# A change to a kernel

A Trainium2 kernel in Tile. Each change is traced through the code before it is run; then its result is given, and at the end why.

## The inputs

From the reference program:

~~~python
D_MODEL = 1024
BATCH = 1
SEQ = 1024
DEPTH = 1
N_Q_HEADS = 8
N_KV_HEADS = 2
HEAD_DIM = 64
Q_GROUP = N_Q_HEADS // N_KV_HEADS
ATTN_WIDTH = N_Q_HEADS * HEAD_DIM
KV_WIDTH = N_KV_HEADS * HEAD_DIM
WINDOW = 128
BLOCK = 128
N_BUCKETS = 32
MAX_DISTANCE = 128
NEG_INF = -1e30
SSM_WIDTH = D_MODEL // 2
SSM_GROUP = 16
SSM_GROUPS = SSM_WIDTH // SSM_GROUP
SSM_STATE = 64
DT_MIN = 1e-3
DT_MAX = 1e-1
N_BRANCHES = 2
D_FF = 4 * D_MODEL
IN_WIDTH = ATTN_WIDTH + 2 * KV_WIDTH + SSM_WIDTH + N_BRANCHES * D_MODEL
SPLITS = (ATTN_WIDTH, ATTN_WIDTH + KV_WIDTH, ATTN_WIDTH + 2 * KV_WIDTH,
          ATTN_WIDTH + 2 * KV_WIDTH + SSM_WIDTH, ATTN_WIDTH + 2 * KV_WIDTH + SSM_WIDTH + D_MODEL)
RMS_EPS = 1e-6
kernel_name = "hybrid_swa_sink_s5_gated_block"
_drawn_inputs = setup_inputs
def setup_inputs(seed: int = 0) -> dict:
    key = jax.random.key(seed)
    ks = jax.random.split(key, 24)
    f32 = jnp.float32
    nrm = lambda k, shape, scale: jax.random.normal(k, shape, f32) * scale
    n_idx = jnp.arange(SSM_STATE, dtype=f32)
    return {
        "x": jax.random.normal(ks[0], (BATCH, SEQ, D_MODEL), f32),
        "norm_mix_pre": 1.0 + nrm(ks[1], (DEPTH, D_MODEL), 0.05),
        "norm_mix_post": 1.0 + nrm(ks[2], (DEPTH, D_MODEL), 0.05),
        "norm_mlp_pre": 1.0 + nrm(ks[3], (DEPTH, D_MODEL), 0.05),
        "norm_mlp_post": 1.0 + nrm(ks[4], (DEPTH, D_MODEL), 0.05),
        "w_in": nrm(ks[5], (DEPTH, D_MODEL, IN_WIDTH), D_MODEL ** -0.5),
        "rel_bias": nrm(ks[6], (N_BUCKETS, N_Q_HEADS), 0.5),
        "sinks": nrm(ks[7], (DEPTH, N_Q_HEADS), 0.5),
        "lam_re": -0.5 + nrm(ks[8], (DEPTH, SSM_GROUPS, SSM_STATE), 0.02),
        "lam_im": math.pi * n_idx + nrm(ks[9], (DEPTH, SSM_GROUPS, SSM_STATE), 0.02),
        "log_dt": jax.random.uniform(ks[10], (DEPTH, SSM_GROUPS), f32,
                                     math.log(DT_MIN), math.log(DT_MAX)),
        "b_re": nrm(ks[11], (DEPTH, SSM_GROUPS, SSM_STATE, SSM_GROUP), SSM_GROUP ** -0.5),
        "b_im": nrm(ks[12], (DEPTH, SSM_GROUPS, SSM_STATE, SSM_GROUP), SSM_GROUP ** -0.5),
        "c_re": nrm(ks[13], (DEPTH, SSM_GROUPS, SSM_GROUP, SSM_STATE), SSM_STATE ** -0.5),
        "c_im": nrm(ks[14], (DEPTH, SSM_GROUPS, SSM_GROUP, SSM_STATE), SSM_STATE ** -0.5),
        "d_skip": nrm(ks[15], (DEPTH, SSM_WIDTH), 1.0),
        "w_glu": nrm(ks[16], (DEPTH, SSM_WIDTH, SSM_WIDTH), SSM_WIDTH ** -0.5),
        "w_attn_branch": nrm(ks[17], (DEPTH, ATTN_WIDTH, D_MODEL), ATTN_WIDTH ** -0.5),
        "w_ssm_branch": nrm(ks[18], (DEPTH, SSM_WIDTH, D_MODEL), SSM_WIDTH ** -0.5),
        "w_out": nrm(ks[19], (DEPTH, D_MODEL, D_MODEL), D_MODEL ** -0.5),
        "w_ff_in": nrm(ks[20], (DEPTH, D_MODEL, D_FF), D_MODEL ** -0.5),
        "w_ff_out": nrm(ks[21], (DEPTH, D_FF, D_MODEL), D_FF ** -0.5),
    }
def setup_inputs(seed=0):
    import zlib
    import numpy as np
    out = dict(_drawn_inputs(seed))
    spreads = {}
    factors = {'sinks': 23.348, 'lam_re': 64.0, 'b_re': 2.729, 'b_im': 2.8, 'c_re': 2.741, 'c_im': 2.772}
    for name, (base, spread) in spreads.items():
        noise = np.random.default_rng([zlib.crc32(name.encode()), seed]).standard_normal(out[name].shape)
        drawn = base * np.exp(spread * noise) if base else spread * noise
        out[name] = __import__('jax').numpy.asarray(drawn.astype(out[name].dtype))
    for name, factor in factors.items():
        out[name] = (out[name] * factor).astype(out[name].dtype)
    return out
~~~

## The kernel

This version passes the check below. Parts that the changes do not touch are left out, as marked.

~~~python
import itertools
import math
from contextlib import ExitStack
import concourse.bass as bass
from concourse import mybir
from concourse.masks import make_identity
F32 = mybir.dt.float32
F32R = mybir.dt.float32r
I32 = mybir.dt.int32
BF16 = mybir.dt.bfloat16
AF = mybir.ActivationFunctionType
ALU = mybir.AluOpType
D = 1024
L = 1024
P = 128
NH, NKV, DH, G = 8, 2, 64, 4
NBK = 32
SW = 512
EPS = 1e-6
C_Q, C_K, C_U, C_GA, C_GS = 0, 512, 768, 1280, 2304
NC = 16
TWO_PI = (6.28125, 1.9350051879882812e-3, 3.0199159795074593e-07)
W_OUT_PASSES = ((0, 1, 2), (3, 4, 5), (6, 7))
GELU_C = math.sqrt(2.0 / math.pi)
class Recorder:
    def __init__(self, ops, eng):
        self.ops, self.eng = ops, eng
    def __getattr__(self, name):
        return lambda *a, **k: self.ops.append(lambda: getattr(self.eng, name)(*a, **k))
class WeightQueue:
    RAW, HL = 2, 3
    def __init__(self, blk, raws):
        self.blk = blk
        self.raws = raws
        self.loaded = []
        self.n_load = 0
        self.in_use = 0
        self.ready = []
        self.pending = []
        self.live = 0
        self.ready_ring = 0
        self.halves = []
    def load(self, n=RAW):
        while self.in_use < n and self.n_load < len(self.raws):
            src, shape, own = self.raws[self.n_load]
            raw = self.blk.rawp.tile([P, 2048], F32, tag="raw", name="raw")
            n_pieces = src.shape[1] // 1024
            if self.n_load < 2:
# ... lines 49 to 51 left out
                self.load_half()
            else:
                self.blk.nc.sync.dma_start(out=raw[:, 0:n_pieces * 1024], in_=src)
            self.loaded.append((raw, [(i, shape, own[i]) for i in range(n_pieces)]))
            self.n_load += 1
            self.in_use += 1
    def load_half(self):
        out, src = self.halves.pop(0)
        self.blk.nc.sync.dma_start(out=out, in_=src)
    def pump(self, n=99):
        self.flush()
        while self.loaded and n:
            n -= 1
            raw, pieces = self.loaded[0]
            i, shape, own = pieces[0]
            if not own and self.live + self.ready_ring >= self.HL:
                break
            pieces.pop(0)
            last = not pieces
            if last:
                self.loaded.pop(0)
            src = raw[:, i * 1024:(i + 1) * 1024]
            if len(shape) == 2:
                src = src.rearrange("p (k c) -> p k c", k=shape[0])
            piece, lo = self.blk.split_w(src, shape, own)
            self.ready.append((piece, not own))
            self.ready_ring += not own
            self.pending.append((lo, last))
    def flush(self):
        for lo, last in self.pending:
            lo()
            self.in_use -= last
        self.pending = []
        self.load()
    def get(self):
        if not self.ready:
            self.pump()
        self.flush()
        piece, ring = self.ready.pop(0)
        self.live += ring
        self.ready_ring -= ring
        return piece
    def done(self, n=1):
        self.live -= n
class Block:
    def __init__(self, ctx, tc, I, out):
        self.tc, self.nc, self.I, self.out = tc, tc.nc, I, out
        pool = lambda name, bufs, **kw: ctx.enter_context(tc.tile_pool(name=name, bufs=bufs, **kw))
# ... lines 100 to 104 left out
        self.rawp = pool("raw", 2)
        self.hlp = pool("hl", 3)
        self.sm = pool("sm", 3)
        self.psp = pool("ps", 8, space=bass.MemoryType.PSUM)
        self.dram = pool("dram", 1, space=bass.MemoryType.DRAM)
        self.side = []
        self.credit = 0
        self.lo_eng = None
        self.wq = WeightQueue(self, self.weights())
    def big(self, shape, dt=F32R):
        return self.b16.tile([P] + shape, dt, tag="b16", name="b16")
    def r(self, shape, dt=F32):
        return self.r8.tile([P] + shape, dt, tag="r8", name="r8")
    def t(self, shape, dt=F32):
        return self.t2.tile([P] + shape, dt, tag="t2", name="t2")
    def small(self, n, name):
        return self.sm.tile([P, n], F32, tag=name, name=name)
    def q(self, shape, dt=F32):
        return self.r4.tile([P] + shape, dt, tag="r4", name="r4")
    def ps(self):
        return self.psp.tile([P, 512], F32, tag="ps", name="ps")
    def split_w(self, src, shape, own=None):
        nc = self.nc
        if own:
            hi, lo = own(shape)
        else:
            hi = self.hlp.tile([P] + shape, F32R, tag="hi", name="hi")
            lo = self.hlp.tile([P] + shape, F32R, tag="lo", name="lo")
        nc.scalar.activation(out=hi, in_=src, func=AF.Copy)
        eng = self.lo_eng or nc.vector
        return (hi, lo), lambda: eng.tensor_tensor(out=lo, in0=src, in1=hi.bitcast(F32), op=ALU.subtract)
    def split(self, src, hi, lo, scale=None, eng=None):
        nc = self.nc
        if scale is None:
            nc.scalar.activation(out=hi, in_=src, func=AF.Copy)
            (eng or nc.vector).tensor_tensor(out=lo, in0=src, in1=hi.bitcast(F32), op=ALU.subtract)
        else:
            nc.scalar.activation(out=hi, in_=src, func=AF.Copy, scale=scale)
            nc.vector.scalar_tensor_tensor(out=lo, in0=src, scalar=scale, in1=hi.bitcast(F32),
                                           op0=ALU.mult, op1=ALU.subtract)
    def mm3(self, ps, terms, first=True, last=True):
        n = len(terms)
        for i, ((ah, al), (bh, bl)) in enumerate(terms):
            self.nc.tensor.matmul(ps, lhsT=ah, rhs=bh, start=first and i == 0, stop=False)
            self.nc.tensor.matmul(ps, lhsT=ah, rhs=bl, start=False, stop=False)
            self.nc.tensor.matmul(ps, lhsT=al, rhs=bh, start=False, stop=last and i == n - 1)
    def tick(self, n=1):
        self.credit = min(self.credit, 0) + n
        while self.credit > 0 and self.side:
            try:
                cost = next(self.side[0])
                if cost == "wait":
                    return
                self.credit -= cost
            except StopIteration:
                self.side.pop(0)
    def drain(self):
        while self.side:
            self.tick()
    def weights(self):
        I = self.I
        col, row, half = [8, P], [D], [G, 256]
        none = (None, None)
        def keep(pool, which):
            def own(shape):
                both = pool([2] + shape, F32R)
                return both[:, 0], both[:, 1]
            return tuple(own if i in which else None for i in range(2))
        win = lambda i: (I["win"][i], col, none)
        out = [win(i) for i in range(5)]
        for dp in range(4):
            out += [(I["wab"][dp], half, none), win(5 + dp)]
        out += [win(9 + dp) for dp in range(4)]
        out.append((I["wglu"], half, none))
        for h in range(2):
            out += [(I["wsb"][i], half, none) for i in range(2)]
        for _ in W_OUT_PASSES:
            out += [(I["wout"][k], row, none) for k in range(4)]
        ff1 = lambda c, own=none: (I["ff1"][c], col, own)
        ff2 = lambda c, own=none: (I["ff2"][c], row, own)
        out += [ff1(0), ff1(1, keep(self.big, (1,))), ff2(0)]
        for c in range(1, NC - 1):
            out += [ff1(c + 1), ff2(c)]
        return out + [ff2(NC - 1, keep(self.r, (0, 1)))]
    def consts(self):
        nc, c = self.nc, self.const
        self.ident = c.tile([P, P], F32, name="ident")
        make_identity(nc, self.ident)
        warm = self.small(1, "warm")
        nc.vector.memset(warm, 1.0)
        nc.scalar.activation(out=warm, in_=warm, func=AF.Sqrt)
        self.ones = c.tile([P, P], F32, name="ones")
        nc.gpsimd.memset(self.ones, 1.0)
        self.gn = c.tile([P, 20], F32, name="gn")
        self.sink, self.dsk = self.gn[:, 8:16], self.gn[:, 16:20]
    def square(self, src, acc):
        junk = self.t([D], BF16)
        self.nc.scalar.activation(out=junk, in_=src, func=AF.Square, accum_out=acc)
    def rstds(self, ss, n):
        nc = self.nc
        ms, s0, r0, e, r1 = (self.small(3, a)[:, 0:n] for a in ("ms", "s0", "r0", "e", "r1"))
        nc.vector.tensor_scalar(out=ms, in0=ss[:, 0:n], scalar1=1.0 / D, scalar2=EPS, op0=ALU.mult, op1=ALU.add)
        nc.scalar.activation(out=s0, in_=ms, func=AF.Sqrt)
        nc.vector.reciprocal(out=r0, in_=s0)
        nc.vector.tensor_tensor(out=e, in0=r0, in1=r0, op=ALU.mult)
        nc.vector.tensor_tensor(out=e, in0=e, in1=ms, op=ALU.mult)
        nc.vector.tensor_scalar(out=e, in0=e, scalar1=-0.5, scalar2=1.5, op0=ALU.mult, op1=ALU.add)
        nc.vector.tensor_tensor(out=r1, in0=r0, in1=e, op=ALU.mult)
        return r1
    def to_T(self, src, hi, lo, o):
        for b in range(2):
            ps = self.ps()
            for k in range(4):
                self.nc.tensor.transpose(ps[:, k * P:(k + 1) * P], src[:, (4 * b + k) * P:(4 * b + k + 1) * P], self.ident)
            v = ps.rearrange("p (k t) -> p k t", k=4)
            self.split(v, hi[:, 4 * b:4 * b + 4, o:o + P], lo[:, 4 * b:4 * b + 4, o:o + P])
    def x_load(self, q):
        nc, I = self.nc, self.I
        x, xt = self.r([2, D]), self.r([8, 256])
        for a in range(2):
            nc.sync.dma_start(out=x[:, a], in_=I["x"][0, q * 256 + a * P:q * 256 + a * P + P])
            if q == 0 and a == 0:
                nc.sync.dma_start(out=self.gn, in_=I["gn"])
        if q == 0:
            nc.sync.dma_start(out=xt[:, 0:4], in_=I["xt"][q, :, 0:4])
            self.wq.load(1)
            self.wq.load_half()
            nc.sync.dma_start(out=xt[:, 4:8], in_=I["xt"][q, :, 4:8])
        else:
            nc.sync.dma_start(out=xt, in_=I["xt"][q])
        self.xq[q] = x, xt
    def x_stats(self, q):
        ss = self.small(2, "ssq")
        for a in range(2):
            self.square(self.xq[q][0][:, a], ss[:, a:a + 1])
        r = self.rstds(ss, 2)
        dg = self.t([2, P])
        for a in range(2):
            self.nc.vector.tensor_scalar(out=dg[:, a], in0=self.ident, scalar1=r[:, a:a + 1], scalar2=None, op0=ALU.mult)
        self.xdiag[q] = dg
    def x_scale(self, q):
        nc = self.nc
        ps = self.ps()
        nc.tensor.matmul(ps[:, 0:256], lhsT=self.ones, rhs=self.xdiag[q].rearrange("p a t -> p (a t)"), start=True, stop=True)
        xt = self.xq[q][1]
        hi, lo = self.hT[q // 2]
        ts = slice(q % 2 * 256, q % 2 * 256 + 256)
        late = None
        for b in range(4):
            ks = slice(2 * b, 2 * b + 2)
            for k in range(2 * b, 2 * b + 2):
                nc.vector.scalar_tensor_tensor(out=xt[:, k], in0=xt[:, k], scalar=self.gn[:, k:k + 1], in1=ps[:, 0:256], op0=ALU.mult, op1=ALU.mult)
            nc.scalar.activation(out=hi[:, ks, ts], in_=xt[:, ks], func=AF.Copy)
            if late:
                late()
            late = lambda ks=ks: nc.vector.tensor_tensor(out=lo[:, ks, ts], in0=xt[:, ks], in1=hi[:, ks, ts].bitcast(F32), op=ALU.subtract)
        late()
    def proj(self, piece, h, x=None):
        gen = self.proj_halves(piece, h, x)
        for ps in gen:
            pass
        return ps
    def proj_halves(self, piece, h, x=None):
        ps = self.ps()
        wh, wl = piece
        xh, xl = (x or self.hT)[h]
        for kk in range(2):
            self.mm3(ps, [((wh[:, k, :], wl[:, k, :]), (xh[:, k, :], xl[:, k, :])) for k in range(4 * kk, 4 * kk + 4)],
                     kk == 0, kk == 1)
            if kk == 0:
                self.wq.flush()
            yield ps
    def q_evac(self, ps, g, h):
        qh, ql = self.qa
        sl = slice(4 * h, 4 * h + 4)
        self.split(ps.rearrange("p (n t) -> p n t", n=4), qh[:, sl, g, :], ql[:, sl, g, :], scale=DH ** -0.5)
    def k_evac(self, ps, h):
        sl = slice(512 * h, 512 * h + 512)
        self.split(ps, self.kT[:, 0, sl], self.kT[:, 1, sl])
    def v_evac(self, vt, h):
        nc = self.nc
        pt = self.ps()
        for b in range(4):
            nc.tensor.transpose(pt[:, b * P:(b + 1) * P], vt[:, b * P:(b + 1) * P], self.ident)
        pv = pt.rearrange("p (b c) -> p b c", b=4)
        self.split(pv, self.v[:, 0, 4 * h:4 * h + 4, :], self.v[:, 1, 4 * h:4 * h + 4, :])
    def qkv(self):
        nc = self.nc
        self.lo_eng = self.nc.gpsimd
        self.xq, self.xdiag = {}, {}
        self.hT = [(self.big([8, 512]), self.big([8, 512])) for _ in range(2)]
        self.x_load(0)
        self.wq.load()
        self.x_load(1)
        self.wq.load_half()
        self.x_load(2)
        self.small_loads()
        self.x_stats(0)
        self.wq.pump(2)
        self.x_scale(0)
        self.x_load(3)
        self.wq.pump(1)
        self.x_stats(1)
        self.qa = (self.big([8, G, P]), self.big([8, G, P]))
        pieces = [self.wq.get() for _ in range(3)]
        bias = self.bias_setup()
        even = [(g, k, p) for k in range(8) for g in range(3) for p in range(2)]
        head = [(0, 0, 0), (1, 0, 0), (0, 1, 0), (1, 1, 0)]
        for k in range(2, 8):
            head += [(0, k, 0), (1, k, 0), (0, k - 2, 1)]
        head += [(0, 6, 1), (0, 7, 1)] + [(1, k, 1) for k in range(8)] + [(2, k, p) for p in range(2) for k in range(8)]
        for qt in range(4):
            h = qt // 2
            if qt % 2 == 0:
                ps = [self.ps() for _ in range(3)]
            ts = slice(qt % 2 * 256, qt % 2 * 256 + 256)
            xh, xl = self.hT[h]
            seq = even if qt else head
            for n, (g, k, p) in enumerate(seq):
                wh, wl = pieces[g]
                o = ps[g][:, ts]
                first = not any(e[0] == g for e in seq[:n])
                last = not any(e[0] == g for e in seq[n + 1:])
                if p:
                    nc.tensor.matmul(o, lhsT=wl[:, k], rhs=xh[:, k, ts], start=first, stop=last)
                else:
                    nc.tensor.matmul(o, lhsT=wh[:, k], rhs=xh[:, k, ts], start=first, stop=False)
                    nc.tensor.matmul(o, lhsT=wh[:, k], rhs=xl[:, k, ts], start=False, stop=last)
                if n == (28 if qt else 39) and qt + 1 < 4:
                    self.x_scale(qt + 1)
                    if qt + 2 < 4:
                        self.x_stats(qt + 2)
            if qt == 3:
                self.lo_eng = None
            if qt % 2:
                for g in range(3):
                    self.q_evac(ps[g], g, h)
                    if h:
                        self.wq.done()
                        self.wq.pump()
            if qt:
                next(bias)
        piece = self.wq.get()
        for h in range(2):
            ps = self.proj(piece, h)
            if h:
                self.wq.done()
                self.wq.pump()
            self.q_evac(ps, 3, h)
        self.kT = self.r([2, L], F32R)
        piece = self.wq.get()
        for h in range(2):
            ps = self.proj(piece, h)
            if h:
                self.wq.done()
                self.wq.pump()
            self.k_evac(ps, h)
        next(bias, None)
        piece = self.wq.get()
        vt = []
        for h in range(2):
            vt.append(self.t([512]))
            ps = self.proj(piece, h)
            if h:
                self.wq.done()
                self.wq.pump()
            self.nc.scalar.activation(out=vt[h], in_=ps, func=AF.Copy)
        self.v = self.r([2, 8, P], F32R)
        for h in range(2):
            self.v_evac(vt[h], h)
    def small_loads(self):
        ro = self.t([P + NH])[0:NBK]
        self.oh, self.rb = ro[:, 0:P], ro[:, P:P + NH]
        self.nc.sync.dma_start(out=ro, in_=self.I["ohrb"])
    def table_loads(self):
        self.tabA, self.tabB = self.r([2048]), self.r([2048])
        self.nc.sync.dma_start(out=self.tabA[:, 0:1072], in_=self.I["ssm"])
    def bias_setup(self):
        nc = self.nc
        yield
        ps = self.ps()
        nc.tensor.matmul(ps[0:NH, 0:P], lhsT=self.rb, rhs=self.oh, start=True, stop=True)
        vec = self.t([3, P])[0:NH]
        nc.vector.memset(vec, -1e30)
        nc.vector.tensor_copy(vec[:, 1, :], ps[0:NH, 0:P])
        self.nsink = self.const.tile([P, NH], F32, name="nsink")
        nc.vector.tensor_scalar(out=self.nsink, in0=self.sink, scalar1=-1.0, scalar2=None, op0=ALU.mult)
        yield
        w = 3 * P - 1
        vd = self.dram.tile([NH, P, w], F32, name="vecd")
        vec = vec.rearrange("h a j -> h (a j)")[:, 0:w]
        nc.sync.dma_start(out=vd, in_=vec.unsqueeze(1).to_broadcast([NH, P, w]))
        yield
        self.bias = self.r([NH, 256])
        nc.sync.dma_start(
            out=self.bias,
            in_=bass.AP(vd.tensor, vd.offset + P - 1, [[w - 1, P], [P * w, NH], [1, 256]]),
        )
    def a_scores(self, n, kv, st):
        nc = self.nc
        qh, ql = self.qa
        kk, k0, b0 = (256, (n - 1) * P, 0) if n else (P, 0, P)
        S, mx = st["S"], st["mx"]
        pr = slice(kv * DH, kv * DH + DH)
        for gp in range(2):
            ps = self.ps().rearrange("p (g s) -> p g s", g=2)
            for gi in range(2):
                g = gp * 2 + gi
                h = kv * G + g
                self.mm3(ps[:, gi, 0:kk], [((qh[pr, n, g, :], ql[pr, n, g, :]),
                                            (self.kT[pr, 0, k0:k0 + kk], self.kT[pr, 1, k0:k0 + kk]))])
            for gi in range(2):
                h = kv * G + gp * 2 + gi
                nc.vector.tensor_tensor_reduce(
                    out=S[:, h, 0:kk], in0=ps[:, gi, 0:kk], in1=self.bias[:, h, b0:256],
                    op0=ALU.add, op1=ALU.max, scale=1.0, scalar=-3.0e38, accum_out=mx[:, h:h + 1])
    def a_softmax(self, n, kv, st):
        nc = self.nc
        kk = 256 if n else P
        S = st["S"]
        hs = slice(kv * G, kv * G + G)
        nm, rs, es, rd = (self.small(G, a) for a in ("nm", "rs", "es", "rd"))
        nc.vector.scalar_tensor_tensor(out=nm, in0=st["mx"][:, hs], scalar=-1.0, in1=self.nsink[:, hs], op0=ALU.mult, op1=ALU.min)
        nc.vector.tensor_tensor(out=es, in0=self.sink[:, hs], in1=nm, op=ALU.add)
        for g in range(G):
            h = kv * G + g
            nc.scalar.activation(out=S[:, h, 0:kk], in_=S[:, h, 0:kk], func=AF.Exp,
                                 bias=nm[:, g:g + 1], accum_out=rs[:, g:g + 1])
        nc.scalar.activation(out=es, in_=es, func=AF.Exp)
        nc.vector.tensor_tensor(out=rs, in0=rs, in1=es, op=ALU.add)
        nc.vector.reciprocal(out=rd, in_=rs)
        nc.gpsimd.tensor_tensor(out=S[:, hs, 0:kk], in0=S[:, hs, 0:kk],
                                in1=rd.unsqueeze(2).to_broadcast([P, G, kk]), op=ALU.mult)
    def a_trans(self, n, kv, st):
        for c in range(2 if n else 1):
            PT = self.q([2, 512], F32R)
            st["PT", kv, c] = PT
            ps = self.ps()
            for g in range(G):
                self.nc.tensor.transpose(ps[:, g * P:(g + 1) * P], st["S"][:, kv * G + g, c * P:(c + 1) * P], self.ident)
            self.split(ps, PT[:, 0, :], PT[:, 1, :])
    def a_pv(self, n, kv, st):
        qh, ql = self.qa
        nch = 2 if n else 1
        po = self.ps()
        kb = n - nch + 1
        PT = [st["PT", kv, c] for c in range(nch)]
        self.mm3(po, [((self.v[:, 0, kb + c, :], self.v[:, 1, kb + c, :]),
                       (PT[c][:, 0, :], PT[c][:, 1, :])) for c in range(nch)])
        pr = slice(kv * DH, kv * DH + DH)
        pv = po.rearrange("p (g t) -> p g t", g=G)
        self.split(pv[pr], qh[pr, n, :, :], ql[pr, n, :, :])
    def attention(self, filler):
        def fill(n):
            for _ in range(n):
                next(filler, None)
        prev = None
        for n in range(9):
            st = {}
            if n < 8:
                st = {"S": self.r([NH, 256]), "mx": self.small(NH, "mx")}
                self.a_scores(n, 0, st)
            if prev:
                self.a_trans(n - 1, 0, prev)
            if n < 8:
                self.a_softmax(n, 0, st)
            fill(1)
            if n < 8:
                self.a_scores(n, 1, st)
            if prev:
                self.a_pv(n - 1, 0, prev)
                self.a_trans(n - 1, 1, prev)
            if n < 8:
                self.a_softmax(n, 1, st)
            fill(1 if n else 2)
            if prev:
                self.a_pv(n - 1, 1, prev)
            prev = st
    def cmul(self, eng, o_re, o_im, a, b, tmp):
        tt = eng.tensor_tensor
        (ar, ai), (br, bi) = a, b
        if o_re is not None:
            tt(out=o_re, in0=ar, in1=br, op=ALU.mult)
            tt(out=tmp[0], in0=ai, in1=bi, op=ALU.mult)
        if o_im is not None:
            tt(out=o_im, in0=ar, in1=bi, op=ALU.mult)
            tt(out=tmp[1], in0=ai, in1=br, op=ALU.mult)
        if o_re is not None:
            tt(out=o_re, in0=o_re, in1=tmp[0], op=ALU.subtract)
        if o_im is not None:
            tt(out=o_im, in0=o_im, in1=tmp[1], op=ALU.add)
    def dexp(self, v, x, new):
        n, r, p = new(), new(), new()
        ni = self.const.tile([P, 16], I32, name="ssm_i")
        v.tensor_scalar(out=x, in0=x, scalar1=-87.0, scalar2=88.5, op0=ALU.max, op1=ALU.min)
        v.tensor_scalar(out=n, in0=x, scalar1=1.4426950408889634, scalar2=12582912.0, op0=ALU.mult, op1=ALU.add)
        v.tensor_scalar(out=n, in0=n, scalar1=-12582912.0, scalar2=None, op0=ALU.add)
        v.scalar_tensor_tensor(out=r, in0=n, scalar=-0.693359375, in1=x, op0=ALU.mult, op1=ALU.add)
        v.scalar_tensor_tensor(out=r, in0=n, scalar=2.12194440e-4, in1=r, op0=ALU.mult, op1=ALU.add)
        v.tensor_scalar(out=p, in0=r, scalar1=1.0 / 5040, scalar2=None, op0=ALU.mult)
        for k in (720, 120, 24, 6, 2):
            v.scalar_tensor_tensor(out=p, in0=p, scalar=1.0 / k, in1=r, op0=ALU.add, op1=ALU.mult)
        v.scalar_tensor_tensor(out=p, in0=p, scalar=1.0, in1=r, op0=ALU.add, op1=ALU.mult)
        v.tensor_scalar(out=p, in0=p, scalar1=1.0, scalar2=None, op0=ALU.add)
        v.tensor_scalar(out=ni, in0=n, scalar1=127.0, scalar2=8388608.0, op0=ALU.add, op1=ALU.mult)
        v.tensor_tensor(out=p, in0=p, in1=ni.bitcast(F32), op=ALU.mult)
        return p
    def ssm_tables(self):
        nc = self.nc
        ops = []
        v, act = Recorder(ops, nc.vector), Recorder(ops, nc.scalar)
        def play(cost=1):
            for op in ops:
                op()
                yield cost
            ops.clear()
        A, B = self.tabA, self.tabB
        at = [1328]
        def new(n=16):
            at[0] += n
            return A[:, at[0] - n:at[0]]
        four = lambda v: v.rearrange("p (c q e) -> p c q e", c=v.shape[1] // 256, q=16)
        self.GW = self.const.tile([P, 3, 11, 16], F32, name="GW")
        lam, BC, CC = A[:, 0:48], four(A[:, 48:560]), four(A[:, 560:1328])
        PW = B[:, 0:288].rearrange("p (c t q) -> p c t q", c=2, t=9)
        BB, tb = four(B[:, 288:800]), four(B[:, 800:1312])
        BD = [v_.rearrange("p (q e) -> p q e", q=16) for v_ in (B[:, 800:1312], A[:, 48:560])]
        lr, li = lam[:, 0:16], lam[:, 16:32]
        dt = self.dexp(v, lam[:, 32:48], new)
        th, ld = new(), new()
        v.tensor_tensor(out=ld, in0=lr, in1=dt, op=ALU.mult)
        v.tensor_tensor(out=th, in0=li, in1=dt, op=ALU.mult)
        yield from play()
        mag = self.dexp(v, ld, new)
        ops1 = list(ops)
        ops.clear()
        n = new()
        v.tensor_scalar(out=n, in0=th, scalar1=1.0 / (2 * math.pi), scalar2=12582912.0, op0=ALU.mult, op1=ALU.add)
        v.tensor_scalar(out=n, in0=n, scalar1=-12582912.0, scalar2=None, op0=ALU.add)
        for c in TWO_PI:
            v.scalar_tensor_tensor(out=th, in0=n, scalar=-c, in1=th, op0=ALU.mult, op1=ALU.add)
        v.tensor_scalar(out=th, in0=th, scalar1=-3.1415925, scalar2=3.1415925, op0=ALU.max, op1=ALU.min)
        sc = new(32)
# ... lines 548 to 579 left out
        v.tensor_tensor(out=fi, in0=fi, in1=den, op=ALU.mult)
        fb = lambda a: a.unsqueeze(2).to_broadcast([P, 16, 16])
        self.cmul(v, BB[:, 0], BB[:, 1], (fb(fr), fb(fi)), (BC[:, 0], BC[:, 1]), (tb[:, 0], tb[:, 1]))
        tmp = new(128).rearrange("p (c t q) -> p c t q", c=2, q=16)
        bc = lambda a, m: a.to_broadcast([P, m, 16])
        def powers(r_, i_, frm, k, to, m):
            k, s_, d = slice(k, k + 1), slice(frm, frm + m), slice(to, to + m)
            self.cmul(v, r_[:, d], i_[:, d], (bc(r_[:, k], m), bc(i_[:, k], m)), (r_[:, s_], i_[:, s_]), (tmp[:, 0, 0:m], tmp[:, 1, 0:m]))
# ... lines 588 to 591 left out
        self.w1d = self.dram.tile([2, P, 2, 8, P], F32, name="w1d")
        pw4 = lambda c, q0, nq, t0, nt: PW[:, c, t0:t0 + nt, q0:q0 + nq].rearrange("p t q -> p q t").unsqueeze(3).to_broadcast([P, nq, nt, 16])
        bb = lambda c: BB[:, c].unsqueeze(2).to_broadcast([P, 16, 8, 16])
        a = (pw4(0, 0, 16, 0, 8), pw4(1, 0, 16, 0, 8))
        T_ = [self.r([16, 8, 16]) for _ in range(2)]
        Vs = [self.r([16, 8, 16]) for _ in range(2)]
        self.cmul(nc.gpsimd, Vs[0], None, a, (bb(0), bb(1)), (T_[0], T_[0]))
        half = lambda v_, i: v_[:, 8 * i:8 * i + 8]
        for i in range(2):
            self.cmul(v, None, half(Vs[1], i), [half(x, i) for x in a], (half(bb(0), i), half(bb(1), i)), (None, half(T_[1], i)))
# ... lines 602 to 617 left out
        dg = self.const.tile([P, 16], F32, name="dg")
        v.tensor_reduce(out=dg, in_=self.ident.rearrange("p (b e) -> p e b", e=16), axis=mybir.AxisListType.X, op=ALU.add)
        yield from play()
        self.kd = self.dram.tile([SW, 240], F32, name="kd")
        self.qd = self.dram.tile([2, 2, DH, 8, 2, P], F32, name="qd")
        T_ = B[:, 1312:1888].rearrange("p (q t e) -> p q t e", q=4, t=9)
        def kernel_part(q4, Q):
            ps = self.ps()
            for q in range(4):
                o = ps[32 * q:32 * q + 32, 0:P]
                for ri in range(2):
                    nc.tensor.matmul(o, lhsT=BD[ri][:, 4 * q4 + q, :], rhs=Q[ri][:, q, 0:8, :].rearrange("p t d -> p (t d)"),
                                     start=ri == 0, stop=ri == 1, tile_position=(0, 32 * q))
            return ps
        def kernel_out(q4, ps):
            ks = self.t([240])
            kv = ks[:, 112:240]
            nc.gpsimd.memset(ks[:, 0:112], 0.0)
            nc.vector.tensor_copy(kv, ps[:, 0:P])
            nc.vector.scalar_tensor_tensor(out=kv[:, 0:16], in0=dg, scalar=self.dsk[:, q4:q4 + 1], in1=kv[:, 0:16], op0=ALU.mult, op1=ALU.add)
            nc.sync.dma_start(out=self.kd[P * q4:P * q4 + P], in_=ks)
        def v_trans(ri, hf):
            pss = []
            for b in range(2):
                ps = self.ps()
                for k in range(4):
                    nc.tensor.transpose(ps[:, k * P:(k + 1) * P], Vs[ri][:, 8 * hf + 4 * b + k].rearrange("p t c -> p (t c)"), self.ident)
                pss.append(ps)
            return pss
        def v_out(ri, hf, pss):
            W = self.r([8, P])
            for b in range(2):
                nc.scalar.activation(out=W[:, 4 * b:4 * b + 4, :], in_=pss[b].rearrange("p (k s) -> p k s", k=4), func=AF.Copy)
            nc.sync.dma_start(out=self.w1d[hf, :, ri], in_=W)
        for q4 in range(4):
            q0 = 4 * q4
            a = (pw4(0, q0, 4, 0, 9), pw4(1, q0, 4, 0, 9))
            cc = lambda c: CC[:, c, q0:q0 + 4].unsqueeze(2).to_broadcast([P, 4, 9, 16])
            Q = [self.q([4, 9, 16]) for _ in range(2)]
            self.cmul(v, Q[0], None, a, (cc(0), cc(1)), (T_, T_))
# ... lines 658 to 671 left out
    def u_proj(self):
        nc = self.nc
        self.ud = self.dram.tile([SW, 8, P], F32, name="ud")
        for cp in range(2):
            ut = self.r([2, 8, P])
            for ci in range(2):
                piece = self.wq.get()
                for h in range(2):
                    for i, ps in enumerate(self.proj_halves(piece, h)):
                        if i == 1:
                            if h:
                                self.wq.done()
                                self.wq.pump()
                            nc.scalar.activation(out=ut[:, ci, :, 64 * h:64 * h + 64], in_=ps.rearrange("p (k j) -> p j k", j=8), func=AF.Copy)
                            if h:
# ... lines 687 to 689 left out
    def ssm(self):
# ... lines 691 to 693 left out
        self.zd = self.dram.tile([SW, 8, P], F32, name="zd")
        def load1(hf):
            xT[hf], W1[hf] = self.r([16, P]), self.r([2, 8, P])
            nc.sync.dma_start(out=W1[hf], in_=self.w1d[hf])
            udv = self.ud[256 * hf:256 * hf + 256].rearrange("(g c) j k -> j c g k", c=16)
            for j in range(8):
                nc.sync.dma_start(out=xT[hf][(7 - j) * 16:(8 - j) * 16], in_=udv[j])
        def load2(hf):
            T[hf], Q[hf] = self.r([16, P]), self.r([16, P])
            nc.sync.dma_start(out=Q[hf], in_=self.qd[hf].rearrange("c s q a t -> (c s) (q a) t"))
            kd = self.kd[256 * hf:256 * hf + 256]
            for r in range(8):
                src = bass.AP(kd.tensor, kd.offset + 16 * r, [[240, 16], [16 * 240, 16], [1, P]])
                nc.sync.dma_start(out=T[hf][r * 16:(r + 1) * 16], in_=src)
        def inputs(hf):
            F[hf] = self.r([2, 8, P])
            nc.gpsimd.memset(F[hf][:, :, :, 0:1], 0.0)
            for ri in range(2):
                for qb in range(2):
                    ps = self.ps().rearrange("p (q k) -> p q k", q=4)
                    for q in range(4):
                        for a in range(2):
                            nc.tensor.matmul(ps[a * DH:a * DH + DH, q, :], lhsT=W1[hf][:, ri, qb * 4 + q, a * DH:a * DH + DH],
                                             rhs=xT[hf][:, 2 * (qb * 4 + q) + a, :], start=True, stop=True)
                    nc.scalar.activation(out=F[hf][:, ri, qb * 4:qb * 4 + 4, 1:P], in_=ps[:, :, 0:P - 1], func=AF.Copy)
        tmp = self.q([2, 2, 256])
        def macc(hf, dst, src, i, n):
            v = nc.gpsimd if hf else nc.vector
            qs = slice(8 * hf, 8 * hf + 8)
            g = lambda c: self.GW[:, c, i, qs].unsqueeze(2).to_broadcast([P, 8, n])
            gb = self.GW[:, 0, i, qs].unsqueeze(1).unsqueeze(3).to_broadcast([P, 2, 8, n])
            t1, t2 = (tmp[:, hf, a, 0:16 * n].rearrange("p (c q n) -> p c q n", c=2, q=8) for a in range(2))
            v.tensor_tensor(out=t1, in0=src, in1=gb, op=ALU.mult)
            v.tensor_tensor(out=t2[:, 0], in0=src[:, 1], in1=g(2), op=ALU.mult)
            v.tensor_tensor(out=t2[:, 1], in0=src[:, 0], in1=g(1), op=ALU.mult)
            v.tensor_tensor(out=t1, in0=t1, in1=t2, op=ALU.add)
            v.tensor_tensor(out=dst, in0=dst, in1=t1, op=ALU.add)
        def scan(hf):
            Fv = F[hf].rearrange("p c q (a b) -> p c q a b", b=8)
            for b in range(1, 8):
                macc(hf, Fv[:, :, :, :, b], Fv[:, :, :, :, b - 1], 0, 16)
                yield "wait"
            for j, i in ((1, 7), (2, 8), (4, 9), (8, 10)):
                macc(hf, Fv[:, :, :, j:16, 7], Fv[:, :, :, 0:16 - j, 7], i, 16 - j)
                yield "wait"
            for b in range(7):
                macc(hf, Fv[:, :, :, 1:16, b], Fv[:, :, :, 0:15, 7], b, 15)
                yield "wait"
        def stack(hf):
            for ri in range(2):
                t1 = tmp[:, hf].rearrange("p a x -> p (a x)")
                t1 = t1.rearrange("p (q k) -> p q k", q=4)
                qs = slice(4 * ri, 4 * ri + 4)
                eng = nc.gpsimd if hf else nc.vector
                eng.tensor_copy(t1[DH:P], F[hf][0:DH, 1, qs])
                eng.tensor_copy(F[hf][0:DH, 1, qs], F[hf][DH:P, 0, qs])
                eng.tensor_copy(F[hf][DH:P, 0, qs], t1[DH:P])
                yield "wait"
        def outputs(hf):
            for gb in range(4):
# ... lines 754 to 766 left out
                nc.scalar.activation(out=w, in_=w, func=AF.Tanh, scale=GELU_C)
                g4 = lambda a: a.rearrange("p (g k) -> p g k", g=4)
                v.scalar_tensor_tensor(out=zt[:, gb % 2:8:2, :], in0=g4(w), scalar=1.0, in1=g4(ps), op0=ALU.add, op1=ALU.mult)
                yield "wait"
# ... lines 771 to 777 left out
        for _ in range(4):
# ... lines 779 to 783 left out
        for step in (scan(1), stack(1)):
            for _ in step:
                pass
        for _ in scan(0):
            yield 8
# ... lines 789 to 792 left out
        for _ in range(5):
            yield "wait"
        yield from outputs(1)
    def stage1(self):
        nc = self.nc
        self.md = self.dram.tile([D, L], F32, name="md")
        qh, ql = self.qa
        for dp in range(4):
            ab = self.wq.get()
            for di in range(2):
                d = dp * 2 + di
                piece = self.wq.get()
                for h in range(2):
# ... lines 806 to 809 left out
                    if h:
                        self.wq.done()
                        self.wq.pump()
                    pa = self.ps()
                    cs = slice(di * P, di * P + P)
# ... lines 815 to 818 left out
                    if (di, h) == (1, 1):
                        self.wq.done()
                        self.wq.pump()
                    nc.vector.tensor_tensor(out=sg, in0=sg, in1=pa, op=ALU.mult)
                    nc.sync.dma_start(out=self.md[d * P:(d + 1) * P, 512 * h:512 * h + 512], in_=sg)
    def glu(self):
# ... lines 825 to 837 left out
        for mp in range(2):
            wh, wl = self.wq.get()
            for mi in range(2):
                m = mp * 2 + mi
                cs = slice(mi * P, mi * P + P)
                for h in range(2):
                    ks = slice(64 * h, 64 * h + 64)
                    part = lambda z: z.rearrange("p (i k) -> p i k", i=8)[:, :, ks]
                    ps = self.ps()
                    self.mm3(ps, [((wh[:, k, cs], wl[:, k, cs]), (part(zh[k // 2][:, k % 2]), part(zl[k // 2][:, k % 2]))) for k in range(4)])
                    if (mi, h) == (1, 1):
                        self.wq.done()
                        self.wq.pump()
                    sg = self.t([8, 64])
                    nc.scalar.activation(out=sg, in_=ps.rearrange("p (i k) -> p i k", i=8), func=AF.Sigmoid, scale=0.5)
# ... lines 853 to 855 left out
    def gates(self):
        self.sig = [self.big([8, 512], F32) for _ in range(2)]
        for d in range(8):
            piece = self.wq.get()
            for h in range(2):
                for ps in self.proj_halves(piece, h):
                    yield d * 2 + h
                if h:
                    self.wq.done()
                    self.wq.pump()
                self.nc.scalar.activation(out=self.sig[h][:, d], in_=ps, func=AF.Sigmoid)
    def stage2(self):
# ... lines 868 to 874 left out
        for h in range(2):
# ... lines 876 to 879 left out
            for dp in range(4):
                sb = self.wq.get()
                for di in range(2):
# ... lines 883 to 893 left out
                    if di:
                        self.wq.done()
                        self.wq.pump()
        self.split(*late)
    def mix_norm(self, jobs, add):
# ... lines 899 to 903 left out
        def residual(j):
            o = jobs[j][1]
            nc.vector.scalar_tensor_tensor(out=o, in0=o, scalar=r[:, j:j + 1], in1=self.g1, op0=ALU.mult, op1=ALU.mult)
            add.tensor_tensor(out=xx[j], in0=xx[j], in1=o, op=ALU.add)
        def second(j):
            t, o, _ = jobs[j]
            self.square(xx[j], s2[:, j:j + 1])
            nc.gpsimd.tensor_tensor(out=o, in0=xx[j], in1=self.g2, op=ALU.mult)
            nc.sync.dma_start(out=self.x1d[t * P:t * P + P], in_=xx[j])
        for j, (t, o, _) in enumerate(jobs):
# ... lines 914 to 932 left out
        for j, (t, o, _) in enumerate(jobs):
            nc.vector.tensor_scalar(out=o, in0=o, scalar1=r[:, j:j + 1], scalar2=None, op0=ALU.mult)
        yield
        for t, o, _ in jobs:
            self.to_T(o, *self.h2[t // 4], t % 4 * P)
            yield
    def mix_out(self):
        nc, I = self.nc, self.I
# ... lines 941 to 943 left out
        self.x1d = self.dram.tile([L, D], F32, name="x1d")
# ... lines 945 to 948 left out
        for ip, tiles in enumerate(W_OUT_PASSES):
            acc = [[self.ps() for _ in range(2)] for _ in tiles]
            for k in range(8):
                wh, wl = self.wq.get()
                for t, ac in zip(tiles, acc):
# ... lines 954 to 956 left out
                    for c in range(2):
# ... lines 958 to 960 left out
                        nc.tensor.matmul(ac[c], lhsT=b, rhs=wh[:, cs], start=False, stop=k == 7)
                for gen in beside[ip - 1][k] if ip else ():
                    next(norms[gen], None)
                self.wq.done()
                self.wq.pump()
            if ip == 1:
                for _ in norms[0]:
                    pass
                self.h2.append((self.big([8, 512]), self.big([8, 512])))
            job = []
            for i, t in enumerate(tiles):
# ... lines 972 to 974 left out
                if t in starts:
                    n, add, steps = starts[t]
                    norms.append(self.mix_norm(job[-n:], add))
                    for _ in range(steps):
                        next(norms[-1])
        self.norms = norms[2:]
    def mlp(self):
        nc, I = self.nc, self.I
        acc = None
        hid = {}
        def ff1_group(piece, c, m, h):
            ff1_evac(self.proj(piece, h, self.h2), c, m, h)
        def ff1_evac(ps, c, m, h):
            rl = self.t([512])
            nc.scalar.activation(out=rl, in_=ps, func=AF.Relu)
            nc.vector.tensor_tensor(out=rl, in0=rl, in1=rl, op=ALU.mult)
            sl = slice(h * 512, h * 512 + 512)
            self.split(rl, hid[c][0][:, m, sl], hid[c][1][:, m, sl])
        def new_hid(c):
            hid[c] = (self.r([2, L], F32R), self.r([2, L], F32R))
        def ff1(c):
            new_hid(c)
            for m in range(2):
                piece = self.wq.get()
                for h in range(2):
                    ff1_group(piece, c, m, h)
                self.wq.done()
                self.wq.pump()
        def ff2(cs, ws, t, n):
            ts = slice(t * P, t * P + P)
            ns = slice(n * 512, n * 512 + 512)
            ps = self.ps()
            self.mm3(ps, [((hid[c][0][:, k, ts], hid[c][1][:, k, ts]), (ws[c][k][0][:, ns], ws[c][k][1][:, ns]))
                          for c in cs for k in range(2)])
            return ps
# ... lines 1010 to 1013 left out
        for i in range(4):
# ... lines 1015 to 1017 left out
            for half, p in enumerate(self.proj_halves(first[i], 0, self.h2)):
                if half or i == 3:
                    for gen in beside[i][half * (i == 3)::2 if i == 3 else 1]:
                        next(gen, None)
            ps.append(p)
            for e in evacs[i]:
                ff1_evac(ps[e], *divmod(e, 2), 0)
        for i in range(4):
            c, m = divmod(i, 2)
            ff1_group(first[i], c, m, 1)
            if i < 3:
                self.wq.done()
            self.wq.pump()
        for c in range(NC - 2):
            if c:
# ... lines 1033 to 1036 left out
            for t in range(8):
                for n in range(2):
                    ps = ff2([c], ws, t, n)
                    a = acc[t // 4][:, t % 4, n * 512:(n + 1) * 512]
                    if c == 0:
                        nc.scalar.activation(out=a, in_=ps, func=AF.Copy)
                    else:
                        nc.vector.tensor_tensor(out=a, in0=a, in1=ps, op=ALU.add)
            self.wq.done(2)
            self.wq.pump()
            del hid[c]
        ff1(NC - 1)
        self.mlp_tail(acc, ff2)
    def mlp_tail(self, acc, ff2):
        nc, I = self.nc, self.I
# ... lines 1052 to 1059 left out
        def finish(t, ss):
            a, xx = acc[t // 4][:, t % 4, :], x1[t // 4][:, t % 4, :]
            nc.vector.tensor_tensor(out=ss[:, 0:1], in0=ss[:, 0:1], in1=ss[:, 1:2], op=ALU.add)
            r = self.rstds(ss, 1)
            for cs in ((slice(0, 512), slice(512, D)) if t == 7 else (slice(0, D),)):
                nc.vector.scalar_tensor_tensor(out=a[:, cs], in0=a[:, cs], scalar=r, in1=g[:, cs], op0=ALU.mult, op1=ALU.mult)
                nc.vector.tensor_tensor(out=xx[:, cs], in0=xx[:, cs], in1=a[:, cs], op=ALU.add)
                nc.sync.dma_start(out=self.out[0, t * P:(t + 1) * P, cs], in_=xx[:, cs])
        prev = None
        for t in range(8):
            a = acc[t // 4][:, t % 4, :]
            ss = self.small(2, "ss2")
            for n in range(2):
                ps = ff2(cs, ws, t, n)
                if prev and n == 0:
                    finish(*prev)
                an = a[:, n * 512:(n + 1) * 512]
# ... lines 1077 to 1081 left out
    def run(self):
        with self.tc.manual_schedule():
# ... lines 1084 to 1092 left out
            for i, g in enumerate(self.gates()):
                self.tick(10)
                if i == 26:
                    self.drain()
                    next(glu)
                if i == 28:
                    next(glu)
            for _ in glu:
                pass
            self.stage2()
            self.mix_out()
            self.mlp()
def bucket_onehot():
    import numpy as np
    d = np.arange(P)
    half = NBK // 2
    large = half + (np.log(np.maximum(d, 1).astype(np.float32) / half) / math.log(128 / half) * (NBK - half)).astype(np.int32)
    b = np.where(d < half, d, np.minimum(large, NBK - 1))
    oh = np.zeros((NBK, P), np.float32)
    oh[b, P - 1 - d] = 1.0
    return oh
def pack(x, norm_mix_pre, norm_mix_post, norm_mlp_pre, norm_mlp_post, w_in, rel_bias, sinks, lam_re, lam_im, log_dt,
         b_re, b_im, c_re, c_im, d_skip, w_glu, w_attn_branch, w_ssm_branch, w_out, w_ff_in, w_ff_out):
    import numpy as np
    win, wab = np.asarray(w_in)[0], np.asarray(w_attn_branch)[0]
    xT = np.asarray(x)[0].T
    def cols(w):
        n = w.shape[1] // 256
        return w.reshape(8, P, n, 2, P).transpose(2, 1, 3, 0, 4).reshape(n, P, 2048)
    def cols4(w):
        n = w.shape[1] // 512
        return w.reshape(4, P, n, 2, 256).transpose(2, 1, 3, 0, 4).reshape(n, P, 2048)
    def rows(w):
        n = w.shape[0] // 256
        return w.reshape(n, 2, P, D).transpose(0, 2, 1, 3).reshape(n, P, 2048)
    q = win[:, C_Q:C_K].reshape(8, P, 2, 2, 2, DH).transpose(3, 1, 4, 0, 2, 5).reshape(2, P, 2048)
    state = lambda v: np.asarray(v)[0].reshape(16, 2, DH, -1).transpose(1, 2, 0, 3).reshape(P, -1)
    c_state = lambda v: np.asarray(v)[0].reshape(16, 2, 16, DH).transpose(1, 3, 0, 2).reshape(P, -1)
    dt = np.repeat(np.asarray(log_dt).reshape(16, 2).T, DH, axis=0)
    return {
# ... lines 1133 to 1137 left out
        "ssm": np.concatenate([state(lam_re), state(lam_im), dt, state(b_re), state(b_im), c_state(c_re), c_state(c_im)], axis=1),
        "win": np.concatenate([q, cols(win[:, C_K:])]),
        "wab": wab.reshape(2, G, DH, 4, 256).transpose(3, 0, 2, 1, 4).reshape(4, P, 1024),
        "wglu": cols4(np.asarray(w_glu)[0])[0],
# ... lines 1142 to 1149 left out
def kernel(**inputs):
# ... lines 1151 to 1155 left out
    arrays, I = {}, {}
    for name, a in pack(**inputs).items():
        a = _np.ascontiguousarray(a)
        arrays[f"in_{name}_dram"] = a
        I[name] = nc.dram_tensor(f"in_{name}_dram", a.shape, mybir.dt.from_np(a.dtype), kind="ExternalInput").ap()
    out = nc.dram_tensor("out_0_dram", (1, L, D), F32, kind="ExternalOutput").ap()
# ... lines 1162 to 1167 left out
~~~

## The check

Each version is built for the chip and then run in the instruction-level simulator with its race detector on. The run must end, and the outputs must be finite and agree with the reference within bounds. A version can fail by a data race, a semaphore race, a deadlock, NaN or inf, wrong values, a read of memory that it has not written, or a refusal by the build. The simulator fills memory that was never written with NaN and refuses most reads of bytes that still belong to an earlier tile. Tile gives a tile its slot at its first write; tiles of one tag take their slots in the order in which the code first writes them, while other ready work may be reordered; a deadlock over slots is found when the kernel is built. The race detector takes semaphore waits and drains, with what follows from them, as order. Queue order serves between TensorE's matmuls and transposes, except in the row-tile case below; on another engine it does not order a compute instruction's write after an earlier compute instruction's read, whatever the distance. It also counts as data races, when nothing orders them, two engines on one PSUM bank and 32-partition quadrant, reads included; two matmuls from different row tiles of one tiling mode into one bank and quadrant; and two Pool instructions in which different Q7 cores both read or both write the same 16 partitions, the cores being counted from each operand's start partition. A wait on an engine's compute instruction covers its earlier compute instructions. Most reads of SBUF or PSUM bytes last written under another tensor's name are refused, padding included.

## Change 1, to the kernel above

~~~diff
--- before.py
+++ after.py
@@ -170,7 +170,7 @@
                 both = pool([2] + shape, F32R)
                 return both[:, 0], both[:, 1]
             return tuple(own if i in which else None for i in range(2))
-        win = lambda i: (I["win"][i], col, none)
+        win = lambda i: (I["win"][i], col, keep(self.r, (1,)) if i == 1 else none)
         out = [win(i) for i in range(5)]
         for dp in range(4):
             out += [(I["wab"][dp], half, none), win(5 + dp)]
@@ -237,12 +237,15 @@
         ss = self.small(2, "ssq")
         for a in range(2):
             self.square(self.xq[q][0][:, a], ss[:, a:a + 1])
+            if a == 0:
+                yield
+        yield
         r = self.rstds(ss, 2)
         dg = self.t([2, P])
         for a in range(2):
             self.nc.vector.tensor_scalar(out=dg[:, a], in0=self.ident, scalar1=r[:, a:a + 1], scalar2=None, op0=ALU.mult)
         self.xdiag[q] = dg
-    def x_scale(self, q):
+    def x_scale(self, q, stats=()):
         nc = self.nc
         ps = self.ps()
         nc.tensor.matmul(ps[:, 0:256], lhsT=self.ones, rhs=self.xdiag[q].rearrange("p a t -> p (a t)"), start=True, stop=True)
@@ -258,7 +261,11 @@
             if late:
                 late()
             late = lambda ks=ks: nc.vector.tensor_tensor(out=lo[:, ks, ts], in0=xt[:, ks], in1=hi[:, ks, ts].bitcast(F32), op=ALU.subtract)
+            if b:
+                next(stats, None) if stats else None
         late()
+        for _ in stats:
+            pass
     def proj(self, piece, h, x=None):
         gen = self.proj_halves(piece, h, x)
         for ps in gen:
@@ -299,12 +306,14 @@
         self.wq.load_half()
         self.x_load(2)
         self.small_loads()
-        self.x_stats(0)
+        for _ in self.x_stats(0):
+            pass
         self.wq.pump(2)
         self.x_scale(0)
         self.x_load(3)
         self.wq.pump(1)
-        self.x_stats(1)
+        for _ in self.x_stats(1):
+            pass
         self.qa = (self.big([8, G, P]), self.big([8, G, P]))
         pieces = [self.wq.get() for _ in range(3)]
         bias = self.bias_setup()
@@ -330,10 +339,8 @@
                 else:
                     nc.tensor.matmul(o, lhsT=wh[:, k], rhs=xh[:, k, ts], start=first, stop=False)
                     nc.tensor.matmul(o, lhsT=wh[:, k], rhs=xl[:, k, ts], start=False, stop=last)
-                if n == (28 if qt else 39) and qt + 1 < 4:
-                    self.x_scale(qt + 1)
-                    if qt + 2 < 4:
-                        self.x_stats(qt + 2)
+                if n == 39 and qt + 1 < 4:
+                    self.x_scale(qt + 1, self.x_stats(qt + 2) if qt + 2 < 4 else ())
             if qt == 3:
                 self.lo_eng = None
             if qt % 2:
@@ -344,12 +351,11 @@
                         self.wq.pump()
             if qt:
                 next(bias)
+            if qt == 2:
+                self.wq.pump()
         piece = self.wq.get()
         for h in range(2):
             ps = self.proj(piece, h)
-            if h:
-                self.wq.done()
-                self.wq.pump()
             self.q_evac(ps, 3, h)
         self.kT = self.r([2, L], F32R)
         piece = self.wq.get()
@@ -370,8 +376,8 @@
                 self.wq.pump()
             self.nc.scalar.activation(out=vt[h], in_=ps, func=AF.Copy)
         self.v = self.r([2, 8, P], F32R)
-        for h in range(2):
-            self.v_evac(vt[h], h)
+        self.v_evac(vt[0], 0)
+        self.v_late = vt[1]
     def small_loads(self):
         ro = self.t([P + NH])[0:NBK]
         self.oh, self.rb = ro[:, 0:P], ro[:, P:P + NH]
@@ -476,7 +482,10 @@
                 self.a_trans(n - 1, 1, prev)
             if n < 8:
                 self.a_softmax(n, 1, st)
-            fill(1 if n else 2)
+            if n == 0:
+                fill(1)
+                self.v_evac(self.v_late, 1)
+            fill(1)
             if prev:
                 self.a_pv(n - 1, 1, prev)
             prev = st
~~~

### Trace

1. The diff, hunk by hunk.
 - `win`: raw index 1 gets `keep(self.r, (1,))`, so its second piece goes to an `r8` tile instead of the `hi`/`lo` ring.
 - `x_stats`: becomes a generator with two yields; touches `ssq`, the `t2` junk tiles and `dg`.
 - `x_scale`: takes `stats` and steps it at b = 1, 2, 3, then exhausts it.
 - `qkv`, first part: `x_stats(0)` and `x_stats(1)` are exhausted in place.
 - `qkv`, tile loop: `x_scale(qt + 1, ...)` is always at n == 39, formerly 28 for qt > 0.
 - `qkv`, after qt == 2: a new `self.wq.pump()`; the `done`/`pump` pair after the fourth q piece is removed.
 - `v_evac(vt[1], 1)` leaves `qkv`, and its source is kept as `self.v_late`.
 - `attention`: at n == 0 one fill, then the late `v_evac`, then one fill.

2. Which piece is the owned one? `col` is `[8, P]`, and a raw of width 2048 gives `n_pieces` = 2. Raw 0 holds q pieces 0 and 1; raw 1 holds 2 and 3. `own[1]` is therefore q piece 3. `own(shape)` makes `self.r([2, 8, P], F32R)`, which is 2·8·128·4 = 8192 bytes per partition, the size of `x` with `[2, D]`. `both[:, 0]` is [P, 8, 128], and `wh[:, k, :]` in `proj_halves` indexes it as before. `keep` is defined above `win`, and `self.r` is called only at the pump, after the pools exist.

3. Queue counts by hand.
 - `pump(2)` splits pieces 0 and 1, giving ready_ring 2. `pump(1)` first flushes, which writes piece 1's lo, drops `in_use` to 1 and loads raw 2; it then splits piece 2, giving ready_ring 3.
 - Three `get` calls give live 3, ready_ring 0, ready empty. The first one's `flush` emits piece 2's lo.
 - The pump after qt == 2 finds raw 1 with only piece 3 left. `if not own and ...` does not stop it. The hi is written by ACT, ready holds `(piece, False)`, and pending holds `(lo, True)`. The loop goes on to raw 2, piece k: 3 + 0 >= 3, so it breaks.
 - At qt == 3, g = 0: `done` gives live 2. `flush` emits the owned lo, `in_use` becomes 1 and raw 3 is loaded; k is split. v gives 2 + 1 = 3, break.
 - g = 1: live 1, v split. g = 2: live 0; v's lo is flushed, raw 4 is loaded, u0 is split at 0 + 2 < 3, and u1 stops at 3.
 - ready is [q3, k, v, u0], the order in which the code gets them.

4. Does the removed `done` leave the count wrong? For q3 `get` adds `ring`, which is False, to live and subtracts it from ready_ring, so live stays 0. A kept `done` would have gone to -1; its removal matches. Then `get` of k gives live 1, ready_ring 2; its `done` and pump split u1 into a fourth ring tile. Ring slots: k, v and u0 follow q0, q1 and q2; u1 follows k, whose matmuls are already written before that pump. Three `hi` and three `lo` slots suffice.

5. Is the owned lo written before it is read? `eng = self.lo_eng or nc.vector` is evaluated in `split_w` at qt == 2, while `lo_eng` is GpSimd. The operation is emitted in qt == 3's first pump, before `proj(piece, h)`. Its operands are SBUF raw, SBUF hi and SBUF lo, so the Pool engine is allowed. Raw 3's DMA reuses raw 1's slot and is written after that lo in `flush`, so Tile has both readers recorded. No stale weight.

6. Could the owned tile deadlock `r8`? The slot count is in an unseen line of `__init__`. The eight x tiles precede it: `x_stats(3)` is exhausted inside `x_scale(2)` at qt = 1, and `x_scale(3)` reads `xt3` last at qt = 2, n = 39. Both precede the new pump. All eight are dead by then, and the owned tile itself dies after `proj`'s two halves, before `kT` is first written. The peak is no larger than the eight already needed in order, so no cycle comes from it.

7. Generator mechanics. `x_stats(2)` in `x_scale(1)`: b = 1 runs square 0; b = 2 runs square 1; b = 3 runs `rstds`, `dg` and sets `xdiag[2]`, and `next(..., None)` swallows the end. The final loop is empty. For qt == 2 `stats` is `()`: falsy, the conditional gives None, and `for _ in ()` is empty. `x_scale(2)` reads `xdiag[2]` at qt = 1, after it was set. `xdiag[0]` and `xdiag[1]` are set because their generators are exhausted by loops.

8. Does interleaving disturb buffers? `xdiag[q]` is consumed by the matmul at the top of `x_scale`, before the new `dg` is written. `ssq` and the five `rstds` tags have one use in flight against three buffers. `t2` is first written in the same order as before: junk, junk, dg; `late` allocates nothing. The pre-scale tile `x` of q + 1 is another tile than `xt` of q.

9. Does n == 39 exist and come early enough? `even` has 8·3·2 = 48 entries; `head` has 4 + 18 + 2 + 8 + 16 = 48. Entry 39 is inside both. The next qt reads `hT` only after all 48, and each read is a tracked dependency of Tile. PSUM at that point: three accumulators and one broadcast bank out of 8. The broadcast matmul uses its own tile, so its start flag clears no bits of the open groups; the Trainium skill's PSUM page limits the clearing to the bank and quadrants written. At odd qt the start clears bits of the first half, but that half is complete and its data stay.

10. Late v. `self.v[:, :, 4:8]` is now written at attention n = 0. `a_pv(m)` reads blocks up to m: at n = 1 block 0, at n = 5 block 4. The first read of block 4 comes four trips later, so no unwritten read. `v_evac(vt[0], 0)` still writes blocks 0-3 before trip 1. At n = 8 nothing changes.

11. Does the longer life of `vt[1]` block `t2`? Between its write and its evacuation, printed code in `attention` takes no `t2` tile: scores use `r8` and PSUM, softmax uses `sm`. `u_proj` takes `r8` only. `kernel_out` takes one `t2` tile per quarter, each short-lived. What `run` places between is left out; a cycle would need other tiles to exhaust `t2` before the first attention trip, and nothing printed does.

12. PSUM for the late `v_evac`: one bank `pt`, four transposes, then ACT and VectorE reads through `split`, which Tile serialises. At n == 0 `prev` is None, so no `po` is open, and a suspended filler projection has one bank. Fill count: 1 + 1 equals the former 2, so the filler sees the same number of steps.

13. Weighing. Values are unchanged: the same products in the same order per bank. The riskiest new access is the owned q3 lo, closed by `flush` in the qt == 3 pump and again in `get`. The remaining doubt is the slot count of `t2` and the unseen code of `run`. The forecast is a pass.

Verdict before the run: it passes the check (chance of passing: 88 in 100).

### Result

The version passed the check.

## Why change 1 passed

A near version deadlocked:

~~~text
DeadlockException: Deadlock detected!
Tile hi_807 (needed by I-809, InstActivation from kernel.py::133) is waiting for a slot of tag 'hi' (without tag= or offset=, a tile's tag is its name) of pool 'hl' (bufs=3); all of that tag's slots are held by hi_627, hi_685, hi_746.
Tile raw_856 (needed by I-857, InstDMACopy from kernel.py::54) is waiting for a slot of tag 'raw' (without tag= or offset=, a tile's tag is its name) of pool 'raw' (bufs=2); all of that tag's slots are held by raw_625, raw_692.
If the tiles on a line above must be live at the same time, raise bufs= for their tag or give some of them another tag.
  line 1174, in kernel: with _tile.TileContext(nc) as tc:
~~~

From that version to this one:

~~~diff
--- before.py
+++ after.py
@@ -357,7 +357,4 @@
         for h in range(2):
             ps = self.proj(piece, h)
-            if h:
-                self.wq.done()
-                self.wq.pump()
             self.q_evac(ps, 3, h)
         self.kT = self.r([2, L], F32R)
~~~

The weak place is the budget `self.live + self.ready_ring >= self.HL` with HL = 3. Q piece 3 now lives in an `r8` tile, so `get` adds `ring` = False to `live`. This version drops the `self.wq.done()` and `self.wq.pump()` after that piece, so releases match ring acquisitions.

At that point `live` is 0 and `ready_ring` is 3 (k, v, u0). The near version kept the pair. `done` makes `live` -1, the test reads 2 >= 3, and `pump` splits u1 into a fourth `hi` tile. In written order the three slots are here held by k, v and u0, whose matmuls are all written later, k's after this pump; u1 and then u2 still get the slots of k and v, and the tile that waits in the message, `hi_807`, is u3, with u0, u1 and u2 holding the slots.

In the passing version u1 is split only after `done` for k, when k's matmuls are already written.

The trace in hindsight. Step 4 decided it: "a kept `done` would have gone to -1; its removal matches". It did not follow the -1 to the fourth `hi` tile, and step 13 ranked the owned lo as riskiest instead.

Step 6, "the eight already needed in order": `x_load(3)` is written after `x_scale(0)`, so six x tiles are live together, not eight. Step 10, "comes four trips later": block 4 is first read by `a_pv(4)` at trip 5, five trips after trip 0.

Step 11 rested on left-out parts of `run` and `u_proj`, step 6 on the unprinted `r8` slot count. The pass settles both doubts for the build and simulator; a chip run was not run.

To carry over. When a piece moves out of a shared ring into its own tile, check that its release call goes too, and run the counter to the next allocation: one surplus release lets a tile be requested ahead of the reads that free its slot.
